# A change to a kernel

A Trainium2 kernel in raw Bass for eight cores. Each change is traced through the code before it is run; then its result is given, and at the end why.

## The inputs

From the reference program:

~~~python
D_MODEL = 1024
BATCH = 1
SEQ = 512
DEPTH = 1
N_MEM = 256
EPS = 1e-6
D_RNN = D_MODEL
LRU_BLOCKS = 8
LRU_BLOCK = D_RNN // LRU_BLOCKS
LRU_C = 8.0
CONV_W = 4
FOX_HEADS = 8
FOX_HEAD_DIM = D_MODEL // FOX_HEADS
D_FOX = FOX_HEADS * FOX_HEAD_DIM
Q_BLOCK = 128
MEM_HEADS = 4
MEM_HEAD_DIM = D_MODEL // MEM_HEADS
D_MEMATT = MEM_HEADS * MEM_HEAD_DIM
N_BRANCH = 3
D_FF = 4 * D_MODEL
OFF_LRU = 0
OFF_Q = OFF_LRU + D_RNN
OFF_K = OFF_Q + D_FOX
OFF_V = OFF_K + D_FOX
OFF_MQ = OFF_V + D_FOX
OFF_GATE = OFF_MQ + D_MEMATT
OFF_F = OFF_GATE + N_BRANCH * D_MODEL
N_IN = OFF_F + FOX_HEADS
kernel_name = 'hybrid_rglru_fox_memory_block'
_drawn_inputs = setup_inputs
def setup_inputs(seed: int = 0) -> dict:
    key = jax.random.key(seed)
    ks = jax.random.split(key, 26)
    f32 = jnp.float32
    def nrm(k, shape, fan_in):
        return jax.random.normal(k, shape, f32) * (fan_in ** -0.5)
    def gain(k):
        return 1.0 + 0.02 * jax.random.normal(k, (DEPTH, D_MODEL), f32)
    def small(k, shape):
        return 0.01 * jax.random.normal(k, shape, f32)
    a_c = jax.random.uniform(ks[8], (DEPTH, D_RNN), f32, minval=0.9, maxval=0.999)
    a0 = a_c ** (1.0 / LRU_C)
    lru_lambda = jnp.log(a0) - jnp.log1p(-a0)
    return {
        'x': jax.random.normal(ks[0], (BATCH, SEQ, D_MODEL), f32),
        'mem': jax.random.normal(ks[1], (BATCH, N_MEM, D_MODEL), f32),
        'g_mix_pre': gain(ks[2]),
        'w_in': nrm(ks[3], (DEPTH, D_MODEL, N_IN), D_MODEL),
        'conv_w': nrm(ks[4], (DEPTH, CONV_W, D_RNN), CONV_W),
        'conv_b': small(ks[5], (DEPTH, D_RNN)),
        'w_r': nrm(ks[6], (DEPTH, LRU_BLOCKS, LRU_BLOCK, LRU_BLOCK), LRU_BLOCK),
        'b_r': small(ks[7], (DEPTH, LRU_BLOCKS, LRU_BLOCK)),
        'w_i': nrm(ks[9], (DEPTH, LRU_BLOCKS, LRU_BLOCK, LRU_BLOCK), LRU_BLOCK),
        'b_i': small(ks[10], (DEPTH, LRU_BLOCKS, LRU_BLOCK)),
        'lru_lambda': lru_lambda,
        'b_f': jax.random.uniform(ks[11], (DEPTH, FOX_HEADS), f32, minval=1.0, maxval=6.0),
        'g_mem': gain(ks[12]),
        'w_mem_kv': nrm(ks[13], (DEPTH, D_MODEL, 2 * D_MEMATT), D_MODEL),
        'b_gate': small(ks[14], (DEPTH, N_BRANCH, D_MODEL)),
        'w_pa': nrm(ks[15], (DEPTH, D_RNN, D_MODEL), D_RNN),
        'w_pb': nrm(ks[16], (DEPTH, D_FOX, D_MODEL), D_FOX),
        'w_pc': nrm(ks[17], (DEPTH, D_MEMATT, D_MODEL), D_MEMATT),
        'w_o': nrm(ks[18], (DEPTH, D_MODEL, D_MODEL), D_MODEL),
        'g_mix_post': gain(ks[19]),
        'g_mlp_pre': gain(ks[20]),
        'w_up': nrm(ks[21], (DEPTH, D_MODEL, D_FF), D_MODEL),
        'w_down': nrm(ks[22], (DEPTH, D_FF, D_MODEL), D_FF),
        'g_mlp_post': gain(ks[23]),
    }
def setup_inputs(seed=0):
    import zlib
    import numpy as np
    out = dict(_drawn_inputs(seed))
    spreads = {}
    factors = {'g_mix_pre': 3.254,
     'b_r': 64.0,
     'b_i': 64.0,
     'g_mem': 8.0,
     'b_gate': 24.585,
     'g_mix_post': 10.343,
     'g_mlp_pre': 43.203,
     'g_mlp_post': 61.891,
     'conv_b': 8.0}
    for name, (base, spread) in spreads.items():
        noise = np.random.default_rng([zlib.crc32(name.encode()), seed]).standard_normal(out[name].shape)
        drawn = base * np.exp(spread * noise) if base else spread * noise
        out[name] = __import__('jax').numpy.asarray(drawn.astype(out[name].dtype))
    for name, factor in factors.items():
        out[name] = (out[name] * factor).astype(out[name].dtype)
    return out
~~~

## The kernel

This version passes the check below. Parts that the changes do not touch are left out, as marked.

~~~python
import itertools
from contextlib import ExitStack
import numpy as np
import concourse.bass as bass
import concourse.mybir as mybir
F32 = mybir.dt.float32
F32R = mybir.dt.float32r
ALU = mybir.AluOpType
ACT = mybir.ActivationFunctionType
AX = mybir.AxisListType
NCORES = 8
P = 128
T = 512
OWN = T // NCORES
RUN = OWN // 2
EARLY = T // 2
NT = T // P
D = 1024
KD = D // P
HALF = D // 2
NM = 256
MT = NM // P
HEADS = 8
# ... lines 24 to 31 left out
MEM_SCALE = float(D // MEM_HEADS) ** -0.5
MASKED = -1e30
LOG1P_TERMS = (1 / 15, 1 / 13, 1 / 11, 1 / 9, 1 / 7, 1 / 5, 1 / 3)
# ... lines 35 to 47 stand in the diff
STREAMED = [n for n, key in enumerate(SLOTS) if key[0] != "lru"]
STREAM_ROW = {n: j for j, n in enumerate(STREAMED)}
# ... lines 50 to 56 stand in the diff
        buffer[n] = min(free_at, key=lambda b: (free_at[b], b))
# ... lines 58 to 64 stand in the diff
LOAD_ORDER = sorted((n for n in range(len(SLOTS)) if n not in LRU_SLOTS[LRU_RAWS:]), key=lambda n: (SINCE[n], SLOTS[n] != ("lru", 0), n))
RAW_BUFS = 1 + max(BUFFER.values())
USES = {n: sum(BUFFER[m] == BUFFER[n] for m in BUFFER if m < n) + 1 for n in BUFFER}
GEMMS = ("q", "mq", "gc", "ga", "gb", "pa", "pc", "pb", "wo")
BANK = {g: n % 2 for n, g in enumerate(GEMMS)}
GATES, BRANCHES = ("gc", "ga", "gb"), ("pa", "pc", "pb")
# ... lines 71 to 75 left out
S_BANK = (4, 5, 6, 7)
S_HEADS = HEADS // 2
S_AT = (EARLY, EARLY + P, 0, P)
# ... lines 79 to 95 stand in the diff
    STEPS += [("forget", 0)] if _b == 0 else [("lru_gates", _b - 1)]
    STEPS += BESIDE_LRU[_b][:1]
    STEPS += [("soft", 0), ("split", 2)] if _b == 0 else []
    STEPS += [("roots", n) for n, batch in enumerate(SCAN_BATCHES) if batch[-1] == _b - 1]
    STEPS += BESIDE_LRU[_b][1:]
    STEPS += [("states", n) for n, batch in enumerate(SCAN_BATCHES) if batch[-1] == _b - 2]
# ... lines 102 to 117 stand in the diff
    STEPS += [("relu", _c)] + four(_next)[:1] + [("hidden", _c)] + four(_next)[1:]
STEPS += four("dn2") + four("dn3") + [("norm_out", 0), ("row_sum", 2)]
TURN_BANK = (4, 2, 6, 4, 2, 2)
X_TILE = (3, 1, 0, 2)
CW, CB, BR, BI, LAM = 0, 4, 5, 6, 7
N_COLS = LAM + 1
N_PARAMS = N_COLS * KD + KD * HEADS + NT * HEADS + NT + NCORES
class Link:
    def __init__(self, eng, sem):
        self.eng, self.sem, self.n = eng, sem, 0
# ... lines 128 to 131 left out
def build_program():
    nc = bass.Bass("TRN2", target_bir_lowering=False)
    dram = lambda name, shape: nc.dram_tensor(name, shape, F32, kind="ExternalInput").ap()
# ... lines 135 to 140 left out
    params_in = dram("params", [P, N_PARAMS])
    g_mix_in = dram("g_mix_cols", [P, D // RUN])
    spread_in = dram("spread_cols", [P, D // RUN + 6 * (HALF // RUN)])
    valid_row_in = dram("valid_row", [HEADS, T])
    y_out = nc.dram_tensor("y", [P, HALF], F32, kind="ExternalOutput").ap()
    ctx = ExitStack()
    with ctx:
# ... lines 148 to 150 left out
        def at(name, kib, shape, dt=F32):
            return nc.alloc_sbuf_tensor_at(name, [P] + shape, dt, offset=base + int(kib * KB))
        def sem(name):
# ... lines 154 to 160 stand in the diff
        lru_lo = [at(f"lru_lo{b}", kib, [D], F32R) for b, kib in enumerate(LRU_AT)]
        lru_hi = [at(f"lru_hi{b}", LRU_HI + 4 * b, [D], F32R) for b in range(2)]
        uT = at("uT", UT, [2, KD, T], F32R)
        u = at("u", U, [NT, D])
        own = at("own", OWNST, [KD, OWN])
# ... lines 166 to 169 left out
        nat = [at(f"nat{n}", NAT + 2 * n, [HALF]) for n in range(2)]
        mem_in = at("mem_in", F + 24, [MT, D])
        memT = at("memT", LRU_W, [2, KD, NM], F32R)
        mem_hl = at("mem_hl", LRU_W, [2, MT, D], F32R)
# ... lines 174 to 187 left out
        tri = at("tri", PR, [T])
        tri_r = at("tri_r", PR, [T], F32R)
        head_of = at("head_of", XCT + 2, [T])
        head_of_r = at("head_of_r", XCT + 2, [T], F32R)
        valid_row = at("valid_row", RR, [T])
# ... lines 193 to 198 left out
        gate = at("gate", GATE, [3, HALF])
        ya = at("ya", YA, [KD, OWN])
        yb = at("yb", YB, [KD, OWN])
# ... lines 202 to 208 stand in the diff
        x_own = at("x_own_sb", XC, [HALF])
# ... lines 210 to 221 stand in the diff
        causal = at("causal", CONST + 1.25, [OWN])
        params = at("params", CONST + 5.25, [N_PARAMS])
        ends = list(itertools.accumulate((0, N_COLS * KD, KD * HEADS, NT * HEADS, NT, NCORES)))
# ... lines 225 to 230 left out
        decay = at("decay", CONST + 4.1875, [NT, HEADS])
        decay_hl = at("decay_hl", CONST + 1.5, [2, NT, HEADS], F32R)
        slope = at("slope", CONST + 4.3125, [2, KD])
        stat = at("stat", CONST + 4.375, [4, 16])
        eps = stat[:, 0, 15:16]
        rows = at("rows", CONST + 4.625, [4, 8])
        ps = ctx.enter_context(nc.psum_tensor("ps", [P, 8, HALF], F32))
        landed = [sem(f"landed{b}") for b in range(RAW_BUFS)]
        lru_landed = [sem(f"lru_landed{b}") for b in range(LRU_RAWS)]
        lru_w_hi, lru_w_lo, lru_w_lo_first, slot_used = sem("lru_w_hi"), sem("lru_w_lo"), sem("lru_w_lo_first"), sem("slot_used")
        act_link, dve_link, pool_link = sem("act_link"), sem("dve_link"), sem("pool_link")
        rows_landed = [sem(f"rows_landed{n}") for n in range(NT + MT)]
        g_mix_landed, g_mix_ready, g_mem_ready, params_landed, spread_landed, bias_ready, late_ready = (
# ... lines 244 to 246 left out
        turned, turned_hi, turned_lo, own_ready = (
            sem("turned"), sem("turned_hi"), sem("turned_lo"), sem("own_ready"))
        nat_ready, nat_turned, nat_used = sem("nat_ready"), sem("nat_turned"), sem("nat_used")
# ... lines 250 to 256 left out
        mm_done, mm_ready = sem("mm_done"), sem("mm_ready")
# ... lines 258 to 260 left out
        scan_t, scan_a, scan_xa, scan_root, scan_in, scanned, ya_ready = (
            sem("scan_t"), sem("scan_a"), sem("scan_xa"), sem("scan_root"), sem("scan_in"), sem("scanned"), sem("ya_ready"))
        gate_in, gate_ready, merged_ready = sem("gate_in"), sem("gate_ready"), sem("merged_ready")
        fox_consts, tri_ready, valid_landed, c_done, c_ready = (
            sem("fox_consts"), sem("tri_ready"), sem("valid_landed"), sem("c_done"), sem("c_ready"))
        fox_q_done, fox_q_hi, fox_q_lo = sem("fox_q_done"), sem("fox_q_hi"), sem("fox_q_lo")
        fs_done, fs_max, fs_exp, fs_p = sem("fs_done"), sem("fs_max"), sem("fs_exp"), sem("fs_p")
        u_hl_hi, u_hl_lo, u_hl_lo_pool = sem("u_hl_hi"), sem("u_hl_lo"), sem("u_hl_lo_pool")
# ... lines 269 to 275 stand in the diff
        relued, hid_turned, hid_ready = sem("relued"), sem("hid_turned"), sem("hid_ready")
        y_ready, stored = sem("y_ready"), sem("stored")
        block = ctx.enter_context(nc.Block())
        def slot_landed(n):
            return landed[BUFFER[n]], 16 * USES[n]
# ... lines 281 to 283 left out
        def used(name, i):
            return slot_used, NUMBER[name, i] + 1
        halves = [slice(h * HALF // 2, (h + 1) * HALF // 2) for h in range(2)]
# ... lines 287 to 290 left out
        def turned_half(bank):
            return ps[:, bank, 0:2 * P].rearrange("p (j s n) -> p j s n", j=2, n=OWN)
        def chunks(t):
            return t.rearrange("p (s j) n -> p j s n", s=2)
# ... lines 295 to 308 left out
        def natural(t):
            return u[:, t].rearrange("p (k n) -> p k n", n=P)
        def split_rows(w, t):
            return uT[:, w, :, t * P:(t + 1) * P]
        @block.sync
        def _(sp):
            def load(n):
                name, i = SLOTS[n]
                if isinstance(SINCE[n], int):
                    sp.wait_ge(slot_used, SINCE[n] + 1)
                if name == "lru":
                    b = LRU_BUFFER[n]
                    sp.dma_start(lru_raw[b][:], lru_w[i]).then_inc(lru_landed[b], 16)
                    return
                b = BUFFER[n]
# ... lines 324 to 334 stand in the diff
                sp.dma_start(raw[b][:], stream[STREAM_ROW[n]]).then_inc(landed[b], 16)
            def window(n):
                sp.dma_start(u[:, X_TILE[n]], x_win[X_TILE[n]]).then_inc(rows_landed[n], 16)
# ... lines 338 to 341 left out
            sp.dma_start(wri_raw[:], wri_in.rearrange("p (h g n) -> p h g n", h=KD, g=2)).then_inc(wri_landed, 16)
            for n in LOAD_ORDER[5:10]:
                load(n)
            for t in range(MT):
# ... lines 346 to 354 stand in the diff
            link = Link(pool, pool_link)
            G.memset(ones[0:OWN + 1], 1.0).then_inc(consts_ready, 1)
            G.memset(eps, EPS).then_inc(eps_ready, 1)
# ... lines 358 to 362 left out
            for h in range(2):
                half = pair[:, h * OWN:(h + 1) * OWN]
# ... lines 365 to 370 left out
            for name, i in STEPS:
# ... lines 372 to 380 left out
                elif name == "mem_scores":
# ... lines 382 to 395 left out
                    for rows_at in (slice(0, 32), slice(32, OWN)):
# ... lines 397 to 399 left out
                        ins = G.affine_select(out=head, in_=head, compare_op=ALU.is_ge, fill=0.0,
                                              base=RUN - 1, pattern=[[0, 2], [-1, EARLY]], channel_multiplier=RUN)
                        if rows_at.start == 0:
# ... lines 403 to 413 stand in the diff
        def _(act):
            A = nc.scalar.activation
            link = Link(act, act_link)
            def split(b):
                act.wait_ge(*lru_slot_landed(b))
                if b >= 2:
                    act.wait_ge(*used("lru", b - 2))
                A(lru_hi[b % 2][:], lru_raw[b % LRU_RAWS][:], ACT.Copy).then_inc(lru_w_hi, 1)
            def norm(n):
# ... lines 423 to 433 left out
            def high(n):
# ... lines 435 to 439 left out
                elif n == NT:
                    act.wait_ge(*used("lru", KD - 1))
                dst = uT[:, 0, :, X_TILE[n] * P:(X_TILE[n] + 1) * P] if n < NT else memT[:, 0, :, (n - NT) * P:(n - NT + 1) * P]
                A(dst, src, ACT.Copy).then_inc(turned_hi, 1)
            def row_norm(n, src, ready, value):
                act.wait_ge(ready, value)
                A(ps[:, SQUARE_BANK], src, ACT.Square, accum_out=stat[:, 0, 8 + n:9 + n]).then_inc(r_sum, 1)
                act.wait_ge(r_total, n + 1)
# ... lines 448 to 455 stand in the diff
                    norm(i)
                elif name == "split":
                    split(i)
                elif name == "high_low":
                    high(i)
                elif name == "nat" and i != "yc":
                    n = NATS.index(i)
                    act.wait_ge(*used(i, 3))
                    A(nat[n % 2][:], ps[:, BANK[i]], ACT.Copy, scale=(FOX_SCALE, MEM_SCALE)[n]).then_inc(nat_ready, 1)
                elif name == "nat_turn":
                    n = NATS.index(i)
                    act.wait_ge(nat_turned, n + 1)
                    A(chunks((qT, mqT, yc)[n][:]), turned_view(NAT_BANK[n]), ACT.Copy).then_inc(nat_used, 1)
                elif name == "gate":
# ... lines 470 to 485 stand in the diff
                elif name == "forget":
                    act.wait_ge(f_done, 1)
                    A(f_row[0:2 * HEADS], ps[0:2 * HEADS, 6], ACT.Copy).then_inc(f_copied, 1)
                elif name == "soft":
# ... lines 490 to 492 left out
                    A(soft[:, 2], soft[:, 1], ACT.Exp, scale=-1.0).then_inc(soft_exp, 1)
# ... lines 494 to 547 left out
                elif name == "wk":
                    if i == 0:
                        act.wait_ge(*used("wmv", 3))
                    for h in (2 * i, 2 * i + 1):
                        act.wait_ge(*((slot_used, number + 1) if h % 2 else (fox_q_done, i + 1)))
                        A(by_head(fox_q[:, 0], h), head_rows(WK_BANK[h % 3]), ACT.Copy).then_inc(fox_q_hi, 1)
                elif name == "scores":
# ... lines 555 to 562 stand in the diff
                    A(turned_probs(0, i), turned_scores(i), ACT.Copy).then_inc(ft_hi, 1)
                elif name == "mix" and i % 2 == 0:
                    act.wait_ge(mix_done, i + 1)
                    A(mixed_rows(fox_mixed[:, i], "h s"), mixed_rows(ps[:, 4 + i % 4], "s h"), ACT.Copy).then_inc(mix_a, 1)
                elif name == "yb":
                    act.wait_ge(yb_turned, i + 1)
                    A(chunks(yb[:])[:, i], ps[:, S_BANK[i], HALF // 2:HALF // 2 + P].rearrange("p (s n) -> p s n", n=OWN),
                      ACT.Copy).then_inc(yb_ready, 1)
# ... lines 571 to 578 left out
        def _(dve):
            V = nc.vector
            link = Link(dve, dve_link)
            def low(hi_sem, value, dst, src, hi, lo_sem):
                dve.wait_ge(hi_sem, value)
                V.tensor_tensor(dst, src, hi.bitcast(F32), ALU.subtract).then_inc(lo_sem, 1)
            def norm(n):
                x = u[:, X_TILE[n]] if n < NT else mem_in[:, n - NT]
                gain, there, value = (g_mix_all, g_mix_ready, 1) if n < NT else (g_mem_all, g_mem_ready, 1)
# ... lines 588 to 594 left out
            def high_low(n):
                src = turned_bank(n)
                dst, t = (uT, X_TILE[n]) if n < NT else (memT, n - NT)
# ... lines 598 to 609 left out
            def spread(dst, columns):
                blocks = columns.shape[-1]
                return V.transpose(dst.rearrange("p (b n) -> p b n", n=RUN), columns.unsqueeze(2).broadcast_to([P, blocks, RUN]))
            def row_rstd(n):
                dve.wait_ge(r_std, n + 1)
                link(V.reciprocal(stat[:, 3, 8 + n:9 + n], stat[:, 2, 8 + n:9 + n]))
                return stat[:, 3, 8 + n:9 + n]
            def gate_sum(g):
                dve.wait_ge(*used(g, 3))
                dve.wait_ge(bias_ready, 3)
                b = GATES.index(g)
                V.tensor_tensor(gate[:, b], gate[:, b], ps[:, BANK[g]], ALU.add).then_inc(gate_in, 1)
            def branch_sum(g):
                b, out = GATES.index("g" + g[1]), ps[:, BANK[g]]
# ... lines 624 to 662 stand in the diff
                    ins = V.scalar_tensor_tensor(out=xc[b % 2][:, s:T], in0=ps[:, 4 + b % 2, 0:T - s],
                                                 scalar=cols[:, CW + CONV_W - 1 - s, b:b + 1], in1=xc[b % 2][:, s:T],
                                                 op0=ALU.mult, op1=ALU.add)
# ... lines 666 to 669 left out
            def scan(b):
# ... lines 671 to 674 left out
                V.tensor_tensor_scan(lru_t[s][:], lru_a[s][:], lru_x[s][:], 0.0, ALU.mult, ALU.add).then_inc(scanned, 1)
            for name, i in STEPS:
                number = NUMBER.get((name, i))
                if name == "norm":
                    norm(i)
# ... lines 680 to 685 stand in the diff
                    for n in range(3):
                        spread(gate[:, n], b_gate_cols[:, n]).then_inc(bias_ready, 1)
                elif name == "split" and i:
                    n = i % LRU_RAWS
                    low(lru_w_hi, i + 1, lru_lo[n][:], lru_raw[n][:], lru_hi[i % 2][:], lru_w_lo)
                elif name == "own":
                    dve.wait_ge(turned, i + 1)
# ... lines 693 to 765 left out
                elif name == "states":
                    for b in SCAN_BATCHES[i]:
                        scan(b)
                    for b in SCAN_BATCHES[i]:
                        dve.wait_ge(scanned, b + 1)
                        V.tensor_copy(ya[:, b].rearrange("p (s n) -> p s n", s=2), runs_of(lru_t[b % LRU_RING])).then_inc(ya_ready, 1)
                elif name == "mem_norms":
                    for t in range(MT):
                        norm(NT + t)
# ... lines 775 to 781 stand in the diff
                    dve.wait_ge(valid_landed, 16)
                    h = slice(0, HEADS)
                    V.tensor_scalar(valid_row[h], valid_row[h], -MASKED, MASKED, ALU.mult, ALU.add)
# ... lines 785 to 796 left out
                elif name == "scores":
                    dve.wait_ge(fs_done, i + 1)
                    keys = slice(0, S_KEYS[i])
                    link(V.reduce_max(rows[:, 0, 4 + i:5 + i], ps[:, S_BANK[i], keys], axis=AX.X))
                    V.tensor_scalar(rows[:, 1, 4 + i:5 + i], rows[:, 0, 4 + i:5 + i], -1.0, None, ALU.mult).then_inc(fs_max, 1)
# ... lines 802 to 809 stand in the diff
                    dve.wait_ge(mix_done, i + 1)
                    V.tensor_copy(mixed_rows(fox_mixed[:, i], "h s"), mixed_rows(ps[:, 4 + i % 4], "s h")).then_inc(mix_v, 1)
        @block.tensor
        def _(pe):
            mm = nc.tensor.matmul
# ... lines 815 to 833 left out
            def turn(n):
# ... lines 835 to 846 left out
                ins.then_inc(turned, 1)
            def fill(place):
                for _ in range(FILL[place]):
                    mm(ps[:, FILL_BANK, 0:P], ident[:], ident[:], start=True, stop=True)
            def rest():
                mm(ps[0:1, REST_BANK, 0:REST], ones[0:1, 0:1], ones[0:1, 0:REST], start=True, stop=True)
            def turn_blocks(src, bank, blocks):
                for n, j in enumerate(blocks):
# ... lines 855 to 864 stand in the diff
                number = NUMBER.get((name, i))
                if name == "wmv":
                    pe.wait_ge(*slot_landed(number))
                    pe.wait_ge(mm_ready, i + 1)
# ... lines 869 to 871 left out
                    for kk in range(2):
                        k = 2 * i + kk
                        for h in range(2):
                            for s in range(2):
                                c = kk * D + (2 * s + h) * NM
# ... lines 877 to 890 stand in the diff
                elif name == "nat_turn":
                    n = NATS.index(i)
                    pe.wait_ge(nat_ready, n + 1)
                    if n == 0:
                        pe.wait_ge(turned_lo, 3)
# ... lines 896 to 905 stand in the diff
                        pe.wait_ge(u2T_ready, i + 1)
                    elif c >= 2 and i == 0:
                        pe.wait_ge(relued, c - 1)
# ... lines 909 to 915 stand in the diff
                        pe.wait_ge(hid_ready, c + 1)
                    half_gemm(number, hidden[:, c, 2 * i:2 * i + 2], DN_BANK, c == 0 and i == 0, c == 3 and i == 3)
                    if (name, i) != ("dn3", 3):
                        rest()
                elif name == "hidden":
                    pe.wait_ge(relued, i + 1)
# ... lines 922 to 1008 left out
                elif name == "lru_gates":
# ... lines 1010 to 1015 left out
                    for g in range(2):
                        ins = mm(ps[:, 6 + g], wri_raw[:, i, g], xc[i % 2][:], start=True, stop=True)
                    ins.then_inc(ri_done, 1)
# ... lines 1019 to 1028 stand in the diff
                    pe.wait_ge(*slot_landed(number))
                    if i == 0:
# ... lines 1031 to 1038 stand in the diff
                            c = (h % 2) * D + k * P
                            ins = by_halves(WK_BANK[h % 3], k, raw[BUFFER[number]][:, c:c + P], qT[:, h], True, True)
                        ins.then_inc(slot_used if h % 2 else fox_q_done, 1)
                elif name == "scores":
                    if i == 0:
                        pe.wait_ge(c_ready, 1)
# ... lines 1045 to 1048 left out
                    dst, keys, c = ps[:, S_BANK[i], 0:S_KEYS[i]], slice(0, S_KEYS[i]), slice(S_AT[i], S_AT[i] + P)
# ... lines 1050 to 1057 left out
                elif name == "mix":
                    if i >= 4:
                        pe.wait_ge(mix_v if i % 2 else mix_a, (i - 4) // 2 + 1)
                    late, early, both = slice(EARLY, T), slice(0, EARLY), slice(0, T)
# ... lines 1062 to 1073 stand in the diff
                elif name == "row_sum":
                    pe.wait_ge(r_sum, i + 1)
# ... lines 1076 to 1083 stand in the diff
                    for h in range(2):
                        pe.wait_ge(u2_ready, h + 1)
                        turn_blocks(u2, U2_BANK[h], (2 * h, 2 * h + 1)).then_inc(u2_turned, 1)
# ... lines 1087 to 1092 left out
def kernel(**inputs):
# ... lines 1094 to 1124 left out
    for core in range(NCORES):
# ... lines 1126 to 1131 left out
        before = np.zeros(NCORES, np.float32)
        before[NCORES - core:] = 1
        in_maps.append({**same, "x_win": window.reshape(NT, P, D), "x_own": np.concatenate(np.split(mine, 2, axis=1)),
                        "params": np.concatenate(table + [valid.reshape(NT, P).T, np.tile(before, (P, 1))], axis=1),
                        "valid_row": np.tile(valid, (HEADS, 1))})
# ... lines 1137 to 1140 left out
~~~

## The check

Each version is built for the chip and then run in the instruction-level simulator with its race detector on. The run must end, and the outputs must be finite and agree with the reference within bounds. A version can fail by a data race, a semaphore race, a deadlock, NaN or inf, wrong values, a read of memory that it has not written, or a refusal by the build. The simulator fills memory that was never written with NaN and refuses most reads of bytes that still belong to an earlier tile.

## Change 1, to the kernel above

~~~diff
--- before.py
+++ after.py
@@ -35,13 +35,14 @@
 def four(name):
     return [(name, i) for i in range(4)]
 UPS, DOWNS = ("up0", "up1", "up2", "up3"), ("dn0", "dn1", "dn2", "dn3")
-BESIDE = four("q")[1:] + four("mq") + four("gc") + four("ga")
+BESIDE = four("q")[2:] + four("mq") + four("gc") + four("ga")
 BESIDE_LRU = [BESIDE[max(2 * b - 1, 0):2 * b + 1] for b in range(KD)]
-SLOTS = four("q")[:1]
+SLOTS = four("q")[:2]
 for _b in range(KD):
     SLOTS += [("lru", _b)] + BESIDE_LRU[_b]
 SLOTS += [("gb", 0), ("wmk", 0), ("gb", 1), ("wmk", 1), ("gb", 2), ("wmk", 2), ("gb", 3), ("wmk", 3)] + four("pa")
-SLOTS += four("wmv") + four("wk")[:2] + four("pc")[:1] + four("wk")[2:] + four("pc")[1:] + four("wv") + four("pb") + four("wo")
+SLOTS += four("wmv") + four("wk")[:2] + four("pc")[:1] + four("wk")[2:] + four("pc")[1:] + four("wv")
+SLOTS += [(g, i) for g in ("pb", "wo") for i in (0, 2, 1, 3)]
 SLOTS += four("up0") + four("up1") + four("up2") + four("dn0") + four("up3") + four("dn1") + four("dn2") + four("dn3")
 NUMBER = {key: n for n, key in enumerate(SLOTS)}
 LRU_SLOTS = [n for n, key in enumerate(SLOTS) if key[0] == "lru"]
@@ -50,7 +51,8 @@
 FREE_AT_FIRST = -1.0
 LATE_BUFFERS = {8: NUMBER["wmv", 1] + 0.5, 9: NUMBER["wmv", 1] + 0.5, 10: NUMBER["pc", 2] + 0.5, 11: NUMBER["pc", 2] + 0.5,
                 12: NUMBER["pc", 2] + 0.5, 13: NUMBER["pc", 3] + 0.5, 14: NUMBER["pc", 3] + 0.5, 15: NUMBER["pc", 3] + 0.5,
-                16: NUMBER["wv", 3] + 0.5, 17: NUMBER["wv", 3] + 0.5}
+                16: NUMBER["wv", 3] + 0.5, 17: NUMBER["wv", 3] + 0.5,
+                18: NUMBER["pc", 3] + 0.25, 19: NUMBER["pc", 3] + 0.25, 20: NUMBER["pc", 3] + 0.5}
 def assign(numbers, free_at):
     buffer, since = {}, {}
     for n in numbers:
@@ -58,7 +60,7 @@
         since[n] = free_at[buffer[n]]
         free_at[buffer[n]] = n
     return buffer, since
-BUFFER, SINCE = assign(STREAMED, {b: LATE_BUFFERS.get(b, FREE_AT_FIRST) for b in range(18)})
+BUFFER, SINCE = assign(STREAMED, {b: LATE_BUFFERS.get(b, FREE_AT_FIRST) for b in range(21)})
 LRU_RAWS = 3
 LRU_BUFFER, LRU_SINCE = assign(LRU_SLOTS, {b: FREE_AT_FIRST for b in range(LRU_RAWS)})
 SINCE.update(LRU_SINCE)
@@ -79,17 +81,20 @@
 S_KEYS = (T, T, EARLY, EARLY)
 S_AFTER_WK = (4, 8, 8, 8)
 MG_BANK = (2, 3)
+PB_BANK = (1, 4)
+DECAY_BANK = 6
 U2_BANK = (4, 5)
 UP_BANK = (2, 3, 2, 3)
 HID_BANK = (4, 5, 4, 5)
 DN_BANK = 1
 SUM_BANK, SQUARE_BANK = 6, 7
 FILL_BANK, REST_BANK, REST = 1, 0, 32
-FILL = {"start": 16, 1: 4, 2: 4, 3: 8, "post": 2, "first_sum": 9, "second_sum": 4, "turned": 4}
+FILL = {"start": 16, 1: 4, 2: 4, 3: 8, "post": 2, "first_sum": 9, "turned": 4}
 SCAN_BATCHES = ((0, 1), (2, 3), (4, 5), (6, 7))
 LRU_RING = 4
-STEPS = [("gain", 0), ("norm", 0), ("norm", 1), ("turn", 0), ("own", 0), ("norm", 2), ("turn", 1), ("own", 1), ("high_low", 0), ("norm", 3)]
-STEPS += [("turn", 2), ("high_low", 1), ("turn", 3), ("split", 0), ("q", 0), ("high_low", 2), ("high_low", 3), ("params", 0), ("split", 1), ("spread", 0)]
+STEPS = [("gain", 0), ("norm", 0), ("norm", 1), ("turn", 0), ("own", 0), ("params_load", 0), ("norm", 2), ("turn", 1), ("own", 1)]
+STEPS += [("high_low", 0), ("norm", 3), ("turn", 2), ("high_low", 1), ("q", 0), ("turn", 3), ("split", 0), ("q", 1), ("high_low", 2)]
+STEPS += [("high_low", 3), ("params", 0), ("split", 1), ("spread", 0)]
 for _b in range(KD):
     STEPS += [("lru", _b)] + {2: [("nat_turn", "q")], 4: [("nat_turn", "mq")]}.get(_b, [])
     STEPS += [("split", _b + 2)] if 0 < _b < KD - 2 else []
@@ -102,16 +107,16 @@
     STEPS += {1: [("nat", "q")], 2: [("mem_norms", 0)], 3: [("nat", "mq")], 5: [("gate", "gc")],
               7: [("gate", "ga")]}.get(_b, [])
 STEPS += [("turn", 4), ("high_low", 4), ("lru_gates", KD - 1), ("gb", 0), ("wmk", 0), ("mem_q", 0), ("turn", 5), ("roots", 3), ("gb", 1)]
-STEPS += [("wmk", 1), ("mem_q", 1), ("high_low", 5), ("gb", 2), ("wmk", 2), ("states", 3), ("gb", 3), ("wmk", 3), ("mem_q", 2), ("mem_q", 3)]
-STEPS += [("pa", 0), ("mem_scores", 0)] + four("pa")[1:3] + [("mem_hl", 0), ("mem_hl", 1), ("tri", 0), ("mem_turn", 0), ("pa", 3)]
-STEPS += [("branch", "pa"), ("gate", "gb"), ("mask", 0), ("mem_mix", 0), ("mem_mix", 1), ("wmv", 0), ("mem_mix", 2), ("wmv", 1), ("mem_mix", 3), ("wmv", 2)]
-STEPS += [("decay", 0), ("wmv", 3), ("nat", "yc"), ("wk", 0), ("nat_turn", "yc"), ("wk", 1), ("pc", 0), ("wk", 2), ("scores", 0)]
-STEPS += [("wk", 3), ("pc", 1), ("scores", 1), ("u_hl", 3), ("u_hl", 2), ("scores", 2), ("scores", 3), ("u_hl", 0)]
+STEPS += [("wmk", 1), ("mem_q", 1), ("high_low", 5), ("gb", 2), ("wmk", 2), ("states", 3), ("gb", 3), ("wmk", 3), ("mem_q", 2), ("mem_q", 3), ("gate", "gb"), ("tri", 0)]
+STEPS += [("pa", 0), ("mem_scores", 0)] + four("pa")[1:3] + [("mem_hl", 0), ("mem_hl", 1), ("mem_turn", 0), ("pa", 3)]
+STEPS += [("branch", "pa"), ("mask", 0), ("decay", 0), ("late", 0), ("mem_mix", 0), ("mem_mix", 1), ("wmv", 0), ("mem_mix", 2), ("wmv", 1), ("mem_mix", 3), ("wmv", 2)]
+STEPS += [("wmv", 3), ("nat", "yc"), ("wk", 0), ("nat_turn", "yc"), ("wk", 1), ("pc", 0), ("wk", 2), ("scores", 0)]
+STEPS += [("wk", 3), ("pc", 1), ("scores", 1), ("u_hl", 2), ("u_hl", 3), ("scores", 2), ("scores", 3), ("u_hl", 0)]
 STEPS += [("prob_turn", 0), ("prob_turn", 1), ("u_hl", 1), ("pc", 2), ("prob_turn", 2), ("prob_turn", 3), ("pc", 3)]
 STEPS += [("mix", 0), ("mix", 1), ("branch", "pc")] + [("mix", k) for k in range(2, KD)]
-STEPS += four("wv")[:2] + [("yb", 0)] + four("wv")[2:3] + [("yb", 1)] + four("wv")[3:] + [("yb", 2)] + four("pb")[:1] + [("yb", 3)]
-STEPS += four("pb")[1:] + [("branch", "pb")] + four("wo")
-STEPS += [("post", 0), ("row_sum", 0), ("row_sum", 1), ("turn_u2", 0)] + four("up0")
+STEPS += four("wv")[:2] + [("yb", 0), ("wv", 2), ("yb", 1), ("wv", 3), ("yb", 2), ("pb_early", 0), ("pb_early", 2), ("yb", 3)]
+STEPS += [("pb_early", 1), ("pb_early", 3), ("pb", 0), ("pb", 2), ("merge", 0), ("pb", 1), ("pb", 3), ("wo", 0), ("merge", 1), ("wo", 2)]
+STEPS += [("wo", 1), ("wo", 3), ("post", 0), ("row_sum", 0), ("turn_u2", 0)] + four("up0")[:2] + [("norm_h1", 0), ("row_sum", 1)] + four("up0")[2:]
 for _c, _next in enumerate(("up1", "up2", "dn0", "dn1")):
     if _c == 3:
         STEPS += four("up3")
@@ -154,7 +159,7 @@
             return ctx.enter_context(nc.semaphore(name))
         RAW, LRU_W, LRU_HI, UT, U, F, PR, XC, XCT, RR, GATE, OWNST, YA, YC, YB, QT, MQT, NAT, MERGED, CONST = (
             0, 64, 72, 80, 112, 128, 160, 168, 170, 174, 176, 182, 184, 186, 188, 190, 192, 194, 198, 200)
-        SLOT_AT = [RAW + 8 * b for b in range(8)] + [LRU_W, LRU_HI, U, U + 8, PR, F, F + 8, UT + 24, F + 16, F + 24]
+        SLOT_AT = [RAW + 8 * b for b in range(8)] + [LRU_W, LRU_HI, U, U + 8, PR, F, F + 8, UT + 24, F + 16, F + 24, UT, UT + 16, UT + 8]
         raw = [at(f"raw{b}", kib, [2 * D]) for b, kib in enumerate(SLOT_AT)]
         LRU_AT = (LRU_W, LRU_W + 4, YC)
         lru_raw = [at(f"lru_raw{b}", kib, [D]) for b, kib in enumerate(LRU_AT)]
@@ -202,7 +207,7 @@
         yc = at("yc", YC, [KD, OWN])
         prod = nat[1]
         merged = at("merged", MERGED, [HALF])
-        spread_cols = at("spread_cols", MERGED, [D // RUN + 6 * (HALF // RUN)])
+        spread_cols = at("spread_cols", CONST + 1.75, [D // RUN + 6 * (HALF // RUN)])
         g_mem_cols = spread_cols[:, 0:D // RUN]
         b_gate_cols, late_cols = (spread_cols[:, a:a + 3 * HALF // RUN].rearrange("p (g n) -> p g n", g=3)
                                   for a in (D // RUN, D // RUN + 3 * HALF // RUN))
@@ -210,12 +215,14 @@
         g_post = at("g_post", OWNST, [HALF])
         g_pre2 = at("g_pre2", MQT, [HALF])
         g_post2 = at("g_post2", YA, [HALF])
-        h1 = at("h1", UT, [HALF])
-        u2 = at("u2", UT + 2, [HALF])
-        branch = at("branch", UT + 4, [HALF])
-        u2T = at("u2T", UT + 6, [KD, OWN])
-        mg = at("mg", UT + 8, [KD, OWN])
-        hidden = at("hidden", UT + 12, [4, KD, OWN])
+        h1 = at("h1", QT, [HALF])
+        u2 = at("u2", RR, [HALF])
+        branch = at("branch", MERGED, [HALF])
+        u2T = at("u2T", XCT + 2, [KD, OWN])
+        mg = at("mg", XCT, [KD, OWN])
+        hidden = at("hidden", GATE, [4, KD, OWN])
+        g_both = at("g_both", GATE + 4, [HALF])
+        x_pre2 = at("x_pre2", YB, [HALF])
         relu = nat
         ident = at("ident", CONST, [P])
         pair = at("pair", CONST + 0.75, [P])
@@ -269,7 +276,7 @@
         ft_done, ft_hi, ft_lo = sem("ft_done"), sem("ft_hi"), sem("ft_lo")
         mix_done, mix_a, mix_v, yb_nat, yb_turned, yb_ready = (
             sem("mix_done"), sem("mix_a"), sem("mix_v"), sem("yb_nat"), sem("yb_turned"), sem("yb_ready"))
-        mg_turned, mg_ready, late_landed = sem("mg_turned"), sem("mg_ready"), sem("late_landed")
+        pb_done, mg_turned, mg_ready, late_landed = sem("pb_done"), sem("mg_turned"), sem("mg_ready"), sem("late_landed")
         r_sum, r_total, r_std, h1_ready, u2_ready, u2_turned, u2T_ready = (
             sem("r_sum"), sem("r_total"), sem("r_std"), sem("h1_ready"), sem("u2_ready"), sem("u2_turned"),
             sem("u2T_ready"))
@@ -324,11 +331,13 @@
                 if b in (8, 9) and USES[n] == 1:
                     sp.wait_ge(mm_done, 4)
                 elif b in (10, 11) and USES[n] == 1:
-                    sp.wait_ge(u_hl_lo, NT - 1)
-                    sp.wait_ge(u_hl_lo_pool, 1)
+                    sp.wait_ge(u_hl_lo, 2)
+                    sp.wait_ge(u_hl_lo_pool, 2)
                 elif b == 12 and USES[n] == 1:
                     sp.wait_ge(ft_done, 4)
-                elif b in (13, 14, 15) and USES[n] == 1:
+                elif b in (18, 19) and USES[n] == 1:
+                    sp.wait_ge(mix_done, KD // 2)
+                elif b in (13, 14, 15, 20) and USES[n] == 1:
                     sp.wait_ge(mix_done, KD)
                 elif b in (16, 17) and USES[n] == 1:
                     sp.wait_ge(*used("wv", 3))
@@ -346,9 +355,10 @@
                 sp.dma_start(mem_in[:, t], mem_rows[t]).then_inc(rows_landed[NT + t], 16)
             for n in LOAD_ORDER[10:]:
                 load(n)
-            sp.wait_ge(y_ready, 1)
-            sp.dma_start(y_out, branch[:]).then_inc(stored, 16)
-            sp.wait_ge(stored, 16)
+            for h, c in enumerate(halves):
+                sp.wait_ge(y_ready, h + 1)
+                sp.dma_start(y_out[:, c], branch[:, c]).then_inc(stored, 16)
+            sp.wait_ge(stored, 32)
         @block.gpsimd
         def _(pool):
             G = nc.gpsimd
@@ -403,11 +413,11 @@
                             link(ins)
                         else:
                             ins.then_inc(fox_consts, 1)
-                elif name == "u_hl" and i == NT - 1:
+                elif name == "u_hl" and i >= 2:
                     pool.wait_ge(fs_done, 2)
                     link(G.tensor_copy(split_rows(0, i), natural(i)))
                     G.tensor_tensor(split_rows(1, i), natural(i), split_rows(0, i).bitcast(F32), ALU.subtract).then_inc(u_hl_lo_pool, 1)
-                elif (name, i) == ("gate", "gb"):
+                elif (name, i) == ("branch", "pa"):
                     pool.wait_ge(*used("pa", 3))
                     pool.dma_start(x_own[:], x_own_in).then_inc(late_landed, 16)
         @block.scalar
@@ -448,8 +458,6 @@
                 A(stat[:, 2, 8 + n:9 + n], ps[:, SUM_BANK, n:n + 1], ACT.Sqrt, scale=1.0 / D, bias=eps).then_inc(r_std, 1)
             act.dma_start(g_mix_cols[:], g_mix_in).then_inc(g_mix_landed, 16)
             nc.scalar.preload_act_table(ACT.Sqrt)
-            act.dma_start(params[:], params_in).then_inc(params_landed, 16)
-            act.dma_start(spread_cols[:], spread_in).then_inc(spread_landed, 16)
             for name, i in STEPS:
                 number = NUMBER.get((name, i))
                 if name == "norm":
@@ -470,16 +478,19 @@
                     b = GATES.index(i)
                     act.wait_ge(gate_in, b + 1)
                     A(gate[:, b], gate[:, b], ACT.Tanh, scale=0.5).then_inc(gate_ready, 1)
-                elif name == "branch" and i == "pb":
-                    for h in range(2):
-                        act.wait_ge(mg_turned, h + 1)
-                        A(chunks(mg[:])[:, 2 * h:2 * h + 2], turned_half(MG_BANK[h]), ACT.Copy, scale=0.5).then_inc(mg_ready, 1)
+                elif name == "merge":
+                    act.wait_ge(mg_turned, i + 1)
+                    A(chunks(mg[:])[:, 2 * i:2 * i + 2], turned_half(MG_BANK[i]), ACT.Copy, scale=0.5).then_inc(mg_ready, 1)
                 elif name == "post":
                     nc.scalar.preload_act_table(ACT.Sqrt)
                     row_norm(0, ps[:, BANK["wo"]], *used("wo", 3))
+                elif name == "norm_h1":
                     row_norm(1, h1[:], h1_ready, 1)
                 elif name == "norm_out":
                     row_norm(2, ps[:, DN_BANK], slot_used, NUMBER["dn3", 3] + 1)
+                elif name == "params_load":
+                    act.dma_start(params[:], params_in).then_inc(params_landed, 16)
+                    act.dma_start(spread_cols[:], spread_in).then_inc(spread_landed, 16)
                 elif name == "params":
                     act.wait_ge(params_landed, 16)
                     A(wf[:, :, 0], wf_raw[:], ACT.Copy).then_inc(wf_hi, 1)
@@ -555,8 +566,8 @@
                     act.wait_ge(fs_max, i + 1)
                     A(fox_p[:, i, 0:S_KEYS[i]], ps[:, S_BANK[i], 0:S_KEYS[i]], ACT.Exp, bias=rows[:, 1, 4 + i:5 + i],
                       accum_out=rows[:, 2, 4 + i:5 + i]).then_inc(fs_exp, 1)
-                elif name == "u_hl" and i < NT - 1:
-                    act.wait_ge(fs_done, 2 if i == 2 else 4)
+                elif name == "u_hl" and i < 2:
+                    act.wait_ge(fs_done, 4)
                     A(split_rows(0, i), natural(i), ACT.Copy).then_inc(u_hl_hi, 1)
                 elif name == "prob_turn":
                     act.wait_ge(ft_done, i + 1)
@@ -624,39 +635,47 @@
                 dve.wait_ge(*used(g, 3))
                 dve.wait_ge(gate_ready, b + 1)
                 if g == "pa":
-                    for n, dst in enumerate((g_post, g_pre2, g_post2)):
-                        spread(dst[:], late_cols[:, n]).then_inc(late_ready, 1)
-                    dve.wait_ge(late_ready, 3)
                     V.scalar_tensor_tensor(out=merged[:], in0=gate[:, b], scalar=1.0, in1=out, op0=ALU.add,
                                            op1=ALU.mult).then_inc(merged_ready, 1)
                     return
-                dve.wait_ge(merged_ready, BRANCHES.index(g))
-                for c in [slice(0, HALF)] if g == "pc" else halves:
-                    link(V.scalar_tensor_tensor(out=prod[:, c], in0=gate[:, b, c], scalar=1.0, in1=out[:, c], op0=ALU.add,
-                                                op1=ALU.mult))
-                    V.tensor_tensor(merged[:, c], merged[:, c], prod[:, c], ALU.add).then_inc(merged_ready, 1)
+                dve.wait_ge(merged_ready, 1)
+                link(V.scalar_tensor_tensor(out=prod[:], in0=gate[:, b], scalar=1.0, in1=out, op0=ALU.add, op1=ALU.mult))
+                V.tensor_tensor(merged[:], merged[:], prod[:], ALU.add).then_inc(merged_ready, 1)
+            def merge(h):
+                c, b = halves[h], GATES.index("gb")
+                dve.wait_ge(*(used("pb", 3) if h else (pb_done, 1)))
+                dve.wait_ge(gate_ready, b + 1)
+                dve.wait_ge(merged_ready, 2)
+                link(V.scalar_tensor_tensor(out=prod[:, c], in0=gate[:, b, c], scalar=1.0, in1=ps[:, PB_BANK[h], 0:HALF // 2],
+                                            op0=ALU.add, op1=ALU.mult))
+                V.tensor_tensor(merged[:, c], merged[:, c], prod[:, c], ALU.add).then_inc(merged_ready, 1)
+                if h:
+                    dve.wait_ge(late_ready, 3)
+                    dve.wait_ge(late_landed, 16)
+                    link(V.tensor_tensor(g_both[:], g_post[:], g_pre2[:], ALU.mult))
+                    link(V.tensor_tensor(x_pre2[:], x_own[:], g_pre2[:], ALU.mult))
             def post():
-                dve.wait_ge(late_landed, 16)
                 dve.wait_ge(r_sum, 1)
-                link(V.tensor_tensor(branch[:], ps[:, BANK["wo"]], g_post[:], ALU.mult))
+                link(V.tensor_tensor(branch[:], ps[:, BANK["wo"]], g_both[:], ALU.mult))
                 rstd = row_rstd(0)
-                V.scalar_tensor_tensor(out=h1[:], in0=branch[:], scalar=rstd, in1=x_own[:], op0=ALU.mult,
+                for c in halves:
+                    V.scalar_tensor_tensor(out=u2[:, c], in0=branch[:, c], scalar=rstd, in1=x_pre2[:, c],
+                                           op0=ALU.mult, op1=ALU.add).then_inc(u2_ready, 1)
+                link(V.tensor_tensor(h1[:], ps[:, BANK["wo"]], g_post[:], ALU.mult))
+                V.scalar_tensor_tensor(out=h1[:], in0=h1[:], scalar=rstd, in1=x_own[:], op0=ALU.mult,
                                        op1=ALU.add).then_inc(h1_ready, 1)
-                rstd = row_rstd(1)
-                for c in halves:
-                    V.scalar_tensor_tensor(out=u2[:, c], in0=h1[:, c], scalar=rstd, in1=g_pre2[:, c],
-                                           op0=ALU.mult, op1=ALU.mult).then_inc(u2_ready, 1)
             def relu_out(c):
                 dve.wait_ge(slot_used, NUMBER[UPS[c], 3] + 1)
                 if c >= 2:
                     dve.wait_ge(hid_turned, c - 1)
-                V.tensor_scalar(relu[c % 2][:], ps[:, UP_BANK[c]], 0.0, None, ALU.max).then_inc(relued, 1)
+                V.tensor_scalar(relu[c % 2][:], ps[:, UP_BANK[c]], stat[:, 3, 9:10], 0.0, ALU.mult, ALU.max).then_inc(relued, 1)
             def norm_out():
                 dve.wait_ge(r_sum, 3)
                 link(V.tensor_tensor(branch[:], ps[:, DN_BANK], g_post2[:], ALU.mult))
                 rstd = row_rstd(2)
-                V.scalar_tensor_tensor(out=branch[:], in0=branch[:], scalar=rstd, in1=h1[:], op0=ALU.mult,
-                                       op1=ALU.add).then_inc(y_ready, 1)
+                for c in halves:
+                    V.scalar_tensor_tensor(out=branch[:, c], in0=branch[:, c], scalar=rstd, in1=h1[:, c], op0=ALU.mult,
+                                           op1=ALU.add).then_inc(y_ready, 1)
             def convolve(b):
                 dve.wait_ge(xc_begun, b + 1)
                 for s in range(1, CONV_W):
@@ -680,6 +699,13 @@
                 elif name == "gain":
                     dve.wait_ge(g_mix_landed, 16)
                     spread(g_mix_all[:], g_mix_cols[:]).then_inc(g_mix_ready, 1)
+                elif name == "late":
+                    for n, dst in enumerate((g_post, g_pre2, g_post2)):
+                        spread(dst[:], late_cols[:, n]).then_inc(late_ready, 1)
+                elif name == "merge":
+                    merge(i)
+                elif name == "norm_h1":
+                    row_rstd(1)
                 elif name == "spread":
                     dve.wait_ge(spread_landed, 16)
                     spread(g_mem_all[:], g_mem_cols).then_inc(g_mem_ready, 1)
@@ -775,7 +801,7 @@
                 elif name == "decay":
                     dve.wait_ge(c_done, 1)
                     h = slice(0, HEADS)
-                    link(V.tensor_tensor(valid_row[h], ps[h, 3], valid_row[h], ALU.add))
+                    link(V.tensor_tensor(valid_row[h], ps[h, DECAY_BANK], valid_row[h], ALU.add))
                     link(V.tensor_copy(c_rows[h], valid_row[h]))
                     V.tensor_tensor(c_rows[32:32 + HEADS], valid_row[h], c_rows[h].bitcast(F32), ALU.subtract).then_inc(c_ready, 1)
                 elif name == "mask":
@@ -802,8 +828,8 @@
                     dve.wait_ge(fs_exp, i + 1)
                     link(V.reciprocal(rows[:, 3, 4 + i:5 + i], rows[:, 2, 4 + i:5 + i]))
                     V.tensor_scalar(fox_p[:, i, keys], fox_p[:, i, keys], rows[:, 3, 4 + i:5 + i], None, ALU.mult).then_inc(fs_p, 1)
-                elif name == "u_hl" and i < NT - 1:
-                    low(u_hl_hi, (2, 3, 1)[i], split_rows(1, i), natural(i), split_rows(0, i), u_hl_lo)
+                elif name == "u_hl" and i < 2:
+                    low(u_hl_hi, i + 1, split_rows(1, i), natural(i), split_rows(0, i), u_hl_lo)
                 elif name == "prob_turn":
                     low(ft_hi, i + 1, turned_probs(1, i), turned_scores(i), turned_probs(0, i), ft_lo)
                 elif name == "mix" and i % 2:
@@ -855,10 +881,10 @@
                     ins = nc.tensor.transpose(ps[:, bank, n * P:(n + 1) * P], src[:, j * P:(j + 1) * P], ident[:])
                 return ins
             OF_ROWS = {"q": (own, own_ready, 2), "mq": (own, own_ready, 2), "gc": (own, own_ready, 2), "ga": (own, own_ready, 2),
-                       "gb": (own, own_ready, 2), "pc": (yc, nat_used, 3), "pa": (ya, ya_ready, KD), "pb": (yb, yb_ready, 2),
+                       "gb": (own, own_ready, 2), "pc": (yc, nat_used, 3), "pa": (ya, ya_ready, KD),
                        "wo": (mg, mg_ready, 1)}
             BANK_READ = {"gc": (nat_ready, 1), "ga": (nat_ready, 2), "gb": (gate_in, 1), "pa": (gate_in, 2), "pc": (gate_in, 3),
-                         "pb": (merged_ready, 1), "wo": (merged_ready, 2)}
+                         "wo": (merged_ready, 2)}
             pe.wait_ge(consts_ready, 3)
             fill("start")
             for name, i in STEPS:
@@ -877,14 +903,12 @@
                                 ins = mm(ps[s * OWN:(s + 1) * OWN, WMV_BANK + h, 0:NM], mem_mixed[:, k, 2 * s + h],
                                          raw[BUFFER[number]][:, c:c + NM], start=k == 0, stop=k == KD - 1)
                     ins.then_inc(slot_used, 1)
-                elif name in GEMMS:
+                elif name in GEMMS and name != "pb":
                     rows_t, ready, value = OF_ROWS[name]
                     if i == 0:
                         pe.wait_ge(ready, value)
                         if name in BANK_READ:
                             pe.wait_ge(*BANK_READ[name])
-                    elif name == "pb" and i == 1:
-                        pe.wait_ge(ready, 4)
                     elif name == "wo" and i == 1:
                         pe.wait_ge(ready, 2)
                     half_gemm(number, rows_t[:, 2 * i:2 * i + 2], BANK[name], i == 0, i == 3)
@@ -896,10 +920,26 @@
                     elif n == 1:
                         pe.wait_ge(norm_sum, NT + MT)
                     turn_blocks(nat[n % 2], NAT_BANK[n], range(4)).then_inc(nat_turned, 1)
-                elif (name, i) == ("branch", "pb"):
-                    for h in range(2):
-                        pe.wait_ge(merged_ready, 3 + h)
-                        turn_blocks(merged, MG_BANK[h], (2 * h, 2 * h + 1)).then_inc(mg_turned, 1)
+                elif name == "merge":
+                    pe.wait_ge(merged_ready, 3 + i)
+                    turn_blocks(merged, MG_BANK[i], (2 * i, 2 * i + 1)).then_inc(mg_turned, 1)
+                elif name in ("pb", "pb_early"):
+                    half = 0 if name == "pb_early" else 1
+                    number = NUMBER["pb", i]
+                    if name == "pb_early":
+                        pe.wait_ge(*slot_landed(number))
+                        pe.wait_ge(yb_ready, 2 + 2 * (i % 2))
+                        if i == 0:
+                            pe.wait_ge(merged_ready, 1)
+                    for kk in range(2):
+                        for h in range(2):
+                            c = kk * D + h * HALF + half * HALF // 2
+                            ins = mm(ps[h * OWN:(h + 1) * OWN, PB_BANK[half], 0:HALF // 2], yb[:, 2 * i + kk],
+                                     raw[BUFFER[number]][:, c:c + HALF // 2], start=i == 0 and kk == 0, stop=i == 3 and kk == 1)
+                    if half:
+                        ins.then_inc(slot_used, 1)
+                    elif i == 3:
+                        ins.then_inc(pb_done, 1)
                 elif name in UPS:
                     c = UPS.index(name)
                     if c == 0 and i < 2:
@@ -909,7 +949,8 @@
                     elif c == 0 and i == 2:
                         pe.wait_ge(mg_ready, 2)
                     half_gemm(number, u2T[:, 2 * i:2 * i + 2], UP_BANK[c], i == 0, i == 3)
-                    rest()
+                    if c or i >= 2:
+                        rest()
                 elif name in DOWNS:
                     c = DOWNS.index(name)
                     if i == 0:
@@ -1019,10 +1060,9 @@
                 elif name == "decay":
                     pe.wait_ge(tri_ready, 1)
                     pe.wait_ge(decay_ready, 1)
-                    pe.wait_ge(mm_ready, 4)
                     for t in range(NT):
                         for w in range(2):
-                            ins = mm(ps[0:HEADS, 3, t * P:T], decay_hl[:, w, t], tri_r[:, 0:T - t * P],
+                            ins = mm(ps[0:HEADS, DECAY_BANK, t * P:T], decay_hl[:, w, t], tri_r[:, 0:T - t * P],
                                      start=t == 0 and w == 0, stop=t == NT - 1 and w == 1)
                     ins.then_inc(c_done, 1)
                 elif name == "wk":
@@ -1031,8 +1071,6 @@
                         pe.wait_ge(nat_used, 1)
                         pe.wait_ge(merged_ready, 1)
                     for h in (2 * i, 2 * i + 1):
-                        if h == 2:
-                            pe.wait_ge(c_ready, 1)
                         if h >= 3:
                             pe.wait_ge(fox_q_lo, h - 2)
                         for k in range(KD):
@@ -1062,12 +1100,12 @@
                     for j, columns in ((2, late), (3, late), (0, late), (0, early), (1, both)):
                         if i == 0 and j == 2:
                             pe.wait_ge(ft_lo, 2)
-                            pe.wait_ge(u_hl_lo, 1)
+                            pe.wait_ge(u_hl_lo_pool, 1)
                         elif i == 0 and j == 3:
-                            pe.wait_ge(u_hl_lo_pool, 1)
+                            pe.wait_ge(u_hl_lo_pool, 2)
                         elif i == 0:
                             pe.wait_ge(ft_lo, 4)
-                            pe.wait_ge(u_hl_lo, j + 2)
+                            pe.wait_ge(u_hl_lo, j + 1)
                         ins = product(ps[:, 4 + i % 4, columns], lambda w: uT[:, w, i, j * P:(j + 1) * P],
                                       lambda w: fox_pT[:, w, j, columns], j == 2, j == 1)
                     ins.then_inc(mix_done, 1)
@@ -1076,8 +1114,8 @@
                     if i:
                         pe.wait_ge(r_std, i)
                     mm(ps[:, SUM_BANK, i:i + 1], pair[:], stat[:, 0, 8 + i:9 + i], start=True, stop=True).then_inc(r_total, 1)
-                    if i < 2:
-                        fill(("first_sum", "second_sum")[i])
+                    if i == 0:
+                        fill("first_sum")
                 elif name == "post":
                     fill("post")
                 elif name == "turn_u2":
~~~

### Trace

1. Hunks in order.
- SLOTS/STEPS: two `q` slots before the first `lru`; `pb` and `wo` run 0,2,1,3.
- Stream buffers 18, 19, 20 at `UT`, `UT + 16`, `UT + 8`.
- `PB_BANK` (1, 4); `DECAY_BANK` 6.
- Steps `params_load`, `late`, `pb_early`, `merge`, `norm_h1` are added; `tri`, `decay` and gate `gb` move earlier.
- `spread_cols` moves to `CONST + 1.75`. `h1`, `u2`, `branch`, `u2T`, `mg`, `hidden` leave UT. `g_both` and `x_pre2` are new.
- SP waits change; the output goes out in two stores.
- Pool takes `u_hl` 2 and 3; ACT and DVE keep 0 and 1.
- The RMS scale of the second norm moves into `relu_out`.
- PE `decay` loses `mm_ready, 4`; `wk` loses `c_ready` at h == 2.

2. Slot order. BESIDE has 14 entries: b=0 takes q2, b=1 takes q3 and mq0, b=3 takes mq3 and gc0, b=5 takes gc3 and ga0, b=7 takes ga3. `nat q` at b=1 follows q3, `nat mq` at b=3 follows mq3, and the gates at b=5 and b=7 follow gc3 and ga3. PE increments `slot_used` in SLOTS order, since pb and wo run 0,2,1,3 in both lists.

3. Could loads deadlock with four `pb` slots held at once? `pb_early` waits for all four to land before any late `pb` releases one. There are 21 buffers, and these slots depend on numbers up to pc 1, not on pb. Buffers 18/19 sort at `pc 3 + 0.25` and wait for mix_done 4; the mixes need no later load. No cycle appears.

4. Buffer 18 covers uT w=0, k 0..3, and buffer 19 covers w=1, k 0..3. Mix i reads `uT[:, w, i, ...]`, so mix_done 4 frees both. Buffers 20 and 15 hold k 4..7 and wait for mix_done 8. Closed.

5. `u_hl`. Pool does 2 then 3; mix j=2 waits pool 1, and j=3 waits pool 2. ACT/DVE do 0 then 1; `u_hl_lo, j + 1` gives 1 and 2. Rows 2 and 3 are keys only for scores 0 and 1 (`S_KEYS` T, T, EARLY, EARLY), so fs_done 2 is enough. Loads into U wait for both counters at 2. Closed.

6. `pb` data. yb step i fills k=i and k=i+4. pb 0 and 2 read k 0,1 and 4,5, so yb_ready 2 suffices; pb 1 and 3 wait for 4. The h=0 and h=1 outputs are partitions 0..63 and 64..127, different quadrants, so each start clears only its own bits. Each output is 256 fp32, inside a bank. Bank 1's pa reader is covered by merged_ready 1. Bank 4's late half follows yb_ready 4.

7. `merge`: h=0 waits pb_done 1, h=1 waits used pb 3. `g_both` overlays `gate[:, 2]` (GATE+4) after the linked last read. `x_pre2` overlays yb after its last read by PE. mg_ready 1 gives k 0,1,4,5, exactly wo 0 and 2; wo 1 waits for 2.

8. `post`: u2 = ps·g_post·g_pre2·rstd0 + x·g_pre2 is h1·g_pre2 unscaled. The positive per-row factor `stat[:, 3, 9:10]` multiplies before the max, so the algebra holds. `rest()` writes bank 0, which DVE reads for h1; up0 0 and 1 skip it, and up0 2 comes after row_sum 1, which waits r_sum 2, hence h1_ready. Bank 0 is safe.

9. Overlays. `hidden` is 8 KiB over GATE and OWNST; gate, g_both and g_post are all read before the relus. h1 in QT and branch in MERGED follow their old readers. `late` writes OWNST, YA and MQT after branch pa's used pa 3. `spread_cols` takes 1.75 to 2.25 KiB of CONST; causal ends at 1.5 and decay_hl at 1.75. The other occupants there are left out.

10. `decay`. PE's remaining waits are `pe.wait_ge(tri_ready, 1)` and `pe.wait_ge(decay_ready, 1)`; its output is bank 6. The wk wait guarded decay's old bank 3, and score 0 still waits c_ready 1 before the S banks. Which banks mem_mix uses is left out, so bank 6 against it stays open.

11. DVE around the moved step. `mask` issues `V.tensor_scalar(valid_row[h], valid_row[h], -MASKED, MASKED, ALU.mult, ALU.add)` with neither `link` nor `then_inc`. The next DVE step is now `decay`: `dve.wait_ge(c_done, 1)`, then `V.tensor_tensor(valid_row[h], ps[h, DECAY_BANK], valid_row[h], ALU.add)`. Does anything order the read after that write? The Trainium skill (VectorE: DVE Perf Modes) states that the per-op DRAIN does not make a same-engine read-after-write safe; a wait or an explicit drain is needed. The only wait between is c_done, so its chain must pass through a DVE instruction at or behind the mask write.

12. Before the change that chain had `pe.wait_ge(mm_ready, 4)`. mm_ready 4 follows mem_mix 3, and the four mem_mix steps stood between mask and decay. Now both are gone: tri_ready comes from the `tri` step, far ahead of mask. decay_ready's increment is left out, though the decay inputs are the forget gate's soft values, whose steps sit at b=0. Unless a left-out line of mask carries an increment into that chain, c_done can reach its count before the mask write has completed. PE can finish decay while DVE is still at branch pa, so the wait would then be met at once.

13. Outputs: y_ready 1 and 2 guard the two halves; stored reaches 32 from both DMAs before the end. `row_rstd(1)` is linked ahead of `relu_out`. Closed.

14. Weighing. Slots, pb halves, the norm algebra and the UT buffers all close. One fault stands out in the printed lines: the unlinked write of `valid_row` in mask, read by the now adjacent decay with the mm_ready wait removed. It is an unordered same-engine read-after-write that a race detector would report first. The doubt is in the left-out remainder of mask and the source of decay_ready; bank 6 against mem_mix is a second open point, of the same class. The forecast is a data race, held with moderate confidence.

Verdict before the run: it fails with a data race (chance of passing: 46 in 100).

### Result

The version passed the check. It also gave the right result on a Trainium2 chip.

## Why change 1 passed

A near version failed with a data race:

~~~text
PsumBankConflict: PSUM bank conflict (core 0): PE WRITE(ps) and the earlier DVE READ(ps) both use PSUM bank 0, partitions 0-31, and nothing orders them: the earlier instruction is DVE instruction #205 and engine PE is only synchronized with DVE instructions through #204.
Prior Instruction I-1175 : DVE TensorTensor out=[dt.float32@h1_129_set:[[512, 128], [1, 512]]] in=[dt.float32@ps_set:[[4096, 128], [1, 512]], dt.float32@g_post_126_set:[[512, 128], [1, 512]]] op=AluOpType.mult  update:S[dve_link]++1
[cut]
~~~

From that version to this one:

~~~diff
--- before.py
+++ after.py
@@ -950,5 +950,6 @@
                         pe.wait_ge(mg_ready, 2)
                     half_gemm(number, u2T[:, 2 * i:2 * i + 2], UP_BANK[c], i == 0, i == 3)
-                    rest()
+                    if c or i >= 2:
+                        rest()
                 elif name in DOWNS:
                     c = DOWNS.index(name)
~~~

The most exposed place is PSUM bank 0 after `wo`. `BANK["wo"]` is 0 and `REST_BANK` is 0. `post()` now reads that bank twice, the second time in `link(V.tensor_tensor(h1[:], ps[:, BANK["wo"]], g_post[:], ALU.mult))`, after both `u2_ready` increments. PE can therefore turn `u2` and start `up0` while that read is still pending.

In the near version `rest()` followed every `up0` step. Its message names that pair: a PE write to bank 0 against the DVE `TensorTensor` with output `h1` and inputs `ps` and `g_post`, with PE synchronized only through the DVE instruction before it.

This version guards the call with `if c or i >= 2:`. Steps `up0` 0 and 1 write only `UP_BANK[0]`, bank 2. Before `up0` 2, PE runs `row_sum` 1 and its `pe.wait_ge(r_sum, i + 1)`. ACT's second `r_sum` increment comes from `row_norm(1, h1[:], h1_ready, 1)`, and `h1_ready` is raised by the DVE instruction behind the linked bank read. Later `rest()` calls are thus ordered after it.

The deciding rule is in the message and in the Trainium skill's PSUM page: two engines on one bank and quadrant need ordering, whatever the addresses. The chip gave the right result for this version; the near version on a chip is not run.

The trace in hindsight. Step 12 was not proved. It took `pe.wait_ge(decay_ready, 1)` to be met early because "the forget gate's soft values" sit at b=0. That gives when some inputs may exist, not which instruction increments `decay_ready`.

Step 11's test, that the chain into `c_done` must pass a DVE instruction at or behind the `valid_row` write, is right only if `c_done` is the only wait between. Its claim that `c_done` is "the only wait between" was not supported, because lines of `mask` after the `valid_row` write are left out and may hold a link or a wait. Steps 12 and 14 named those lines and the source of `decay_ready` as doubts, yet the verdict was given as if neither ordered the pair. With both open, the printed lines could not show an unordered pair or carry a race verdict. The pass shows that the detector found none; which increment orders the pair is not printed.

The same-engine rule quoted in step 11 stands. Step 10's doubt about bank 6 also produced no failure.

Step 8 did reach the real risk and closed it with the right waits, and its finding survives. Step 14 omitted it from the weighing and ranked the unproved chain above it.

To carry over. When a reordered epilogue reads a PSUM bank again after releasing PE, check every later PE write to that bank, dummy matmuls included, for a wait that follows the last read. When one wait is removed, show that the waits left beside it do not order the pair before calling a race.
